# A change to a kernel

A Trainium2 kernel in Tile. Each change is traced through the code before it is run; then its result is given, and at the end why.

## The inputs

From the reference program:

~~~python
D_MODEL = 1024
BATCH = 1
SEQ = 256
DEPTH = 2
HEAD_DIM = 64
MLA_HEADS = 6
MLA_NOPE = 64
MLA_ROPE = 32
MLA_V = 64
MLA_QK = MLA_NOPE + MLA_ROPE
Q_LORA = 256
KV_LORA = 128
SWA_HEADS = 6
SWA_KV_HEADS = 2
SWA_GROUP = SWA_HEADS // SWA_KV_HEADS
WINDOW = 128
SB_HEADS = 4
BLOCK = 128
NUM_BUCKETS = 32
MAX_DISTANCE = 128
D_FF = 2816
ROPE_THETA = 10000.0
EPS = 1e-6
MLA_WIDTH = MLA_HEADS * MLA_V
SWA_WIDTH = SWA_HEADS * HEAD_DIM
SB_WIDTH = SB_HEADS * HEAD_DIM
D_MIX = MLA_WIDTH + SWA_WIDTH + SB_WIDTH
IN_SIZES = (Q_LORA, KV_LORA, MLA_ROPE,
            SWA_HEADS * HEAD_DIM, SWA_KV_HEADS * HEAD_DIM, SWA_KV_HEADS * HEAD_DIM,
            3 * SB_HEADS * HEAD_DIM)
D_IN = Q_LORA + KV_LORA + MLA_ROPE + (SWA_HEADS + 2 * SWA_KV_HEADS) * HEAD_DIM + 3 * SB_HEADS * HEAD_DIM
kernel_name = "hybrid_mla_swa_stickbreak_macaron"
_drawn_inputs = setup_inputs
def setup_inputs(seed: int = 0) -> dict:
    key = jax.random.key(seed)
    ks = jax.random.split(key, 24)
    f32 = jnp.float32
    def nrm(k, shape, scale):
        return jax.random.normal(k, shape, f32) * scale
    def gain(k, shape):
        return 1.0 + 0.1 * jax.random.normal(k, shape, f32)
    x = jax.random.normal(ks[0], (BATCH, SEQ, D_MODEL), f32)
    c = jax.random.normal(ks[1], (BATCH, D_MODEL), f32)
    offset = jax.random.randint(ks[2], (BATCH, 1), 0, 4096, dtype=jnp.int32)
    positions = offset + jnp.arange(SEQ, dtype=jnp.int32)[None, :]
    return {
        "x": x,
        "c": c,
        "positions": positions,
        "rel_bias": nrm(ks[3], (NUM_BUCKETS, SWA_HEADS), 0.5),
        "norm_g": gain(ks[4], (DEPTH, 3, D_MODEL)),
        "w_mod": nrm(ks[5], (DEPTH, D_MODEL, 9 * D_MODEL), 0.5 * D_MODEL ** -0.5),
        "b_mod": nrm(ks[6], (DEPTH, 9 * D_MODEL), 0.02),
        "w_ffn1_gu": nrm(ks[7], (DEPTH, D_MODEL, 2 * D_FF), D_MODEL ** -0.5),
        "w_ffn1_down": nrm(ks[8], (DEPTH, D_FF, D_MODEL), D_FF ** -0.5),
        "w_in": nrm(ks[9], (DEPTH, D_MODEL, D_IN), D_MODEL ** -0.5),
        "q_a_norm": gain(ks[10], (DEPTH, Q_LORA)),
        "kv_a_norm": gain(ks[11], (DEPTH, KV_LORA)),
        "w_uq": nrm(ks[12], (DEPTH, Q_LORA, MLA_HEADS * MLA_QK), Q_LORA ** -0.5),
        "w_ukv": nrm(ks[13], (DEPTH, KV_LORA, MLA_HEADS * (MLA_NOPE + MLA_V)), KV_LORA ** -0.5),
        "mla_q_norm": gain(ks[14], (DEPTH, MLA_QK)),
        "mla_k_norm": gain(ks[15], (DEPTH, MLA_QK)),
        "swa_q_norm": gain(ks[16], (DEPTH, HEAD_DIM)),
        "swa_k_norm": gain(ks[17], (DEPTH, HEAD_DIM)),
        "sinks": nrm(ks[18], (DEPTH, SWA_HEADS), 0.5),
        "out_norm": gain(ks[19], (DEPTH, D_MIX)),
        "w_out": nrm(ks[20], (DEPTH, D_MIX, D_MODEL), D_MIX ** -0.5),
        "w_ffn2_gu": nrm(ks[21], (DEPTH, D_MODEL, 2 * D_FF), D_MODEL ** -0.5),
        "w_ffn2_down": nrm(ks[22], (DEPTH, D_FF, D_MODEL), D_FF ** -0.5),
    }
def setup_inputs(seed=0):
    import zlib
    import numpy as np
    out = dict(_drawn_inputs(seed))
    spreads = {}
    factors = {'q_a_norm': 5.026,
     'mla_q_norm': 5.45,
     'mla_k_norm': 5.632,
     'swa_q_norm': 4.911,
     'swa_k_norm': 5.381,
     'sinks': 34.649}
    for name, (base, spread) in spreads.items():
        noise = np.random.default_rng([zlib.crc32(name.encode()), seed]).standard_normal(out[name].shape)
        drawn = base * np.exp(spread * noise) if base else spread * noise
        out[name] = __import__('jax').numpy.asarray(drawn.astype(out[name].dtype))
    for name, factor in factors.items():
        out[name] = (out[name] * factor).astype(out[name].dtype)
    return out
~~~

## The kernel

This version passes the check below. Parts that the changes do not touch are left out, as marked.

~~~python
from contextlib import ExitStack
import concourse.bass as bass
import concourse.tile as tile
from concourse import mybir
from concourse._compat import with_exitstack
F32 = mybir.dt.float32
F32R = mybir.dt.float32r
BF16 = mybir.dt.bfloat16
I32 = mybir.dt.int32
U8 = mybir.dt.uint8
AF = mybir.ActivationFunctionType
ALU = mybir.AluOpType
AX = mybir.AxisListType
P = 128
T = 256
D = 1024
KD = 8
DFF = 2816
NFF = DFF // P
EPS = 1e-6
NEG = -1e30
# ... lines 22 to 27 stand in the diff
         0.01, 0.0056234132, 0.0031622776, 0.0017782794, 0.001, 0.0005623413, 0.00031622776, 0.00017782794]
BUCKET_START = [1, 2, 3, 4, 5, 6, 7, 8, 9, 10, 11, 12, 13, 14, 15, 16, 19, 21, 24, 27, 31, 35, 40, 46, 52, 59, 67, 77,
                87, 99, 113]
def two_pi_parts():
    from fractions import Fraction
    import math
    v = Fraction("6.283185307179586476925286766559005768394338798750211641949889")
    out = []
    for _ in range(5):
        e = math.floor(math.log2(float(v)))
        q = Fraction(2) ** (e - 11)
        c = (v // q) * q
        out.append(float(c))
        v -= c
    return out
@with_exitstack
def trunk_kernel(ctx: ExitStack, tc: tile.TileContext, x, c, posc, positions, cols_in, row, w_mod, w_gu1, w_down1, w_in,
                 w_small, w_out, w_gu2, w_down2, out):
    nc = tc.nc
    ACT, DVE, POOL, PE, SP = nc.scalar, nc.vector, nc.gpsimd, nc.tensor, nc.sync
    const = ctx.enter_context(tc.tile_pool(name="const", bufs=1))
    res = ctx.enter_context(tc.tile_pool(name="res", bufs=1))
    raw_p = ctx.enter_context(tc.tile_pool(name="raw", bufs=NRAW))
    hl_p = ctx.enter_context(tc.tile_pool(name="hl", bufs=NHL))
    wk = ctx.enter_context(tc.tile_pool(name="wk", bufs=2))
    g_p = ctx.enter_context(tc.tile_pool(name="g", bufs=3))
    ps = ctx.enter_context(tc.tile_pool(name="ps", bufs=4, space=bass.MemoryType.PSUM))
    def pmm():
        return ps.tile([P, 512], F32, tag="mm", name="mm")
    def pacc():
        return ps.tile([P, 512], F32, tag="acc", name="acc")
    xT = res.tile([P, KD, T], F32, name="xT")
    xa = res.tile([P, KD, T], F32, name="xa")
    h_hi = res.tile([P, KD, T + 2], F32R, name="h_hi")
    h_lo = res.tile([P, KD, T + 2], F32R, name="h_lo")
    hh, hl = h_hi[:, :, 0:T], h_lo[:, :, 0:T]
# ... lines 64 to 70 left out
    ident = cols[:, 0:P]
    tri = cols[:, P:2 * P]
    freqs = cols[:, 256:272]
    c_ng = cols[:, 272:320].rearrange("p (l n r) -> p l n r", l=2, n=3)
    c_on = cols[:, 320:336].rearrange("p (l r) -> p l r", l=2)
    c_qa = cols[:, 336:340].rearrange("p (l r) -> p l r", l=2)
    c_kva = cols[:, 340:342]
    c_bm = cols[:, 342:486].rearrange("p (l v r) -> p l v r", l=2, v=9)
    c_mq = cols[:, 486:488]
    c_mk = cols[:, 488:490]
    c_sq = cols[:, 490:492]
# ... lines 82 to 90 stand in the diff
    ntriT = const.tile([P, P], F32, name="ntriT")
    ident_b = const.tile([P, P], BF16, name="ident_b")
    mq_b = const.tile([P, P], BF16, name="mq_b")
    mk_b = const.tile([P, P], BF16, name="mk_b")
    gtm = const.tile([P, P], U8, name="gtm")
    sel2 = const.tile([P, 2], F32, name="sel2")
    poc = const.tile([P, 2], I32, name="poc")
    rowb = const.tile([P, 140], F32, name="rowb")
    ropeg = rowb[:, 0:128].rearrange("p (l a d) -> p l a d", l=2, a=2)
    sink = rowb[:, 128:140].rearrange("p (l h) -> p l h", l=2)
# ... lines 101 to 115 stand in the diff
        DVE.tensor_scalar(ntriT, triT, -1.0, 1.0, op0=ALU.mult, op1=ALU.add)
        yield
    modc = const.tile([P, 2, 9, 8], F32, name="modc")
    def mod_finish(l, v, n, d):
        m = modc[:, l, v:v + n, d]
        DVE.tensor_tensor(m, m, c_bm[:, l, v:v + n, d], op=ALU.add)
        for i in range(v, v + n):
            m = modc[:, l, i, d]
            if i in (1, 4, 7):
                DVE.scalar_tensor_tensor(m, m, 1.0, c_ng[:, l, i // 3, d], op0=ALU.add, op1=ALU.mult)
# ... lines 126 to 129 left out
    def mod_load(l, v, d, nv, nd):
        m = raw_p.tile([P, 2, D], F32, tag="raw", name="mraw")
        src = w_mod[l].rearrange("(v d p) k -> p v d k", d=KD, p=P)
# ... lines 133 to 152 left out
    def unit(src, shape):
        raw, _ = load(src, shape)
        n = raw.shape[-1]
        his, los = [], []
        half = shape[0] // 2
        for i in range(2):
            hi = hl_p.tile([P, n // 2], F32R, tag="hi", name="hi")
            lo = hl_p.tile([P, n // 2], F32R, tag="lo", name="lo")
            r = raw[:, i * n // 2:(i + 1) * n // 2]
            ACT.activation(hi, r, AF.Copy)
            DVE.tensor_tensor(lo, r, hi.bitcast(F32), op=ALU.subtract)
            for t, v in ((hi, his), (lo, los)):
                t = t.rearrange("p (a b c) -> p a b c", b=shape[1], c=shape[2])
                v.extend(t[:, k, 0] if shape[1] == 1 else t[:, k] for k in range(half))
        return his, los
    def mm3(o, wh, wl, ah, al, start, stop):
        PE.matmul(o, wh, ah, start=start, stop=False)
        PE.matmul(o, wh, al, start=False, stop=False)
        PE.matmul(o, wl, ah, start=False, stop=stop)
    def token_scale(bank):
        sp = bank()
        for b in range(2):
            for i in range(2):
                PE.matmul(sp[:, b:b + 1], ssum[:, i, b * P:(b + 1) * P], ones[:, 0:1], start=i == 0, stop=i == 1)
        v = wk.tile([P, 2], F32, tag="nv", name="nv")
        DVE.tensor_scalar(v, sp[:, 0:2], 1.0 / D, EPS, op0=ALU.mult, op1=ALU.add)
        r = wk.tile([P, 2], F32, tag="nr", name="nr")
        POOL.tensor_tensor(r, v, nhalf[:, 0:2], op=ALU.pow)
        rb = bank()
        for b in range(2):
            PE.matmul(rb[:, b * P:(b + 1) * P], r[:, b:b + 1].to_broadcast([P, P]), ident, start=True, stop=True)
        return rb[:, 0:T]
# ... lines 185 to 190 left out
    def norm(l, n, rb):
        for d in range(KD):
            t = xa[:, d]
            sh = modc[:, l, 3 * n, d:d + 1]
            DVE.tensor_tensor(t, t, rb, op=ALU.mult)
            ACT.activation(hh[:, d], t, AF.Identity, bias=sh)
            DVE.scalar_tensor_tensor(hl[:, d], t, sh, hh[:, d].bitcast(F32), op0=ALU.add, op1=ALU.subtract)
    def residual(l, v, pair, psum, nxt):
# ... lines 199 to 210 left out
        DVE.tensor_tensor(hl[:, ds], xa[:, ds], hh[:, ds].bitcast(F32), op=ALU.subtract)
        sq = wk.tile([P, 2, T], F32, tag="sq", bufs=1, name="sq") if pair else ssum
        ACT.activation(sq, xT[:, ds], AF.Square)
        if pair:
            DVE.tensor_tensor(ssum, ssum, sq, op=ALU.add)
    def down(acc, w, acts, first):
        for i, (ah, al) in enumerate(acts):
            for d in range(KD):
                cs = slice(d * P, (d + 1) * P)
                mm3(acc[d // 2][:, (d % 2) * T:(d % 2 + 1) * T], w[0][i][:, cs], w[1][i][:, cs], ah, al,
# ... lines 221 to 229 stand in the diff
            for d, i in order:
                cs = slice((d % 4) * P, (d % 4 + 1) * P)
                mm3(acc[d // 2][:, (d % 2) * T:(d % 2 + 1) * T], w[0][i][:, cs], w[1][i][:, cs], *acts[i], False,
                    d % 2 == 1 and i == 3)
                if i == 3 and d % 2:
                    residual(l, v, d // 2, acc[d // 2], nxt)
    def ffn(l, n, wgu, wd, nxt, tick, plain=()):
        start = l == 0 and n == 0
        groups = [6] if start else []
# ... lines 239 to 244 stand in the diff
            ACT.activation(rsb, rb, AF.Copy)
            banks = [[pmm() for _ in range(2)] for _ in range(2)]
            for u in range(2):
                w = unit(wgu[f0 // 2, u].rearrange("p k c -> p (k c)"), (4, 2, 2 * P))
                for k in range(4):
                    kk = u * 4 + k
                    for t in range(2):
                        cs = slice(t * P, (t + 1) * P)
                        for a in range(2):
                            mm3(banks[t][a][:, 0:T + 2], w[0][k][:, a, cs], w[1][k][:, a, cs], h_hi[:, kk], h_lo[:, kk],
# ... lines 255 to 257 left out
            gt[f0 // 2] = g_p.tile([P, 2, 2, T], F32R, tag="g", name="g")
            for t in range(2):
                g = gt[f0 // 2][:, t]
                sc = wk.tile([P, 2], F32, tag="shc", name="shc")
                for a in range(2):
                    ACT.activation(sc[:, a:a + 1], banks[t][a][:, T:T + 1], AF.Copy)
                sg = wk.tile([P, T], F32, tag="sg", name="sg")
                DVE.tensor_tensor(sg, banks[t][0][:, 0:T], rsb, op=ALU.mult)
                ACT.activation(sg, sg, AF.Silu, bias=sc[:, 0:1])
                gg = wk.tile([P, T], F32, tag="gg", name="gg")
# ... lines 268 to 303 left out
        def up(f0, G):
            banks = up_first() if G == 6 else up_pair(f0)
            while len(gt) > 2:
                dn()
            for t in range(G):
                f = f0 + t
                if f % 2 == 0:
                    gt[f // 2] = g_p.tile([P, 2, 2, T], F32R, tag="g", name="g")
                g = gt[f // 2][:, f % 2]
                sg = wk.tile([P, T], F32, tag="sg", name="sg")
# ... lines 314 to 321 stand in the diff
                mod_tile(0, i, d, m[:, i])
            mod_finish(0, 0, 2, slice(d, d + 1))
            ACT.activation(xa[:, d], xa[:, d], AF.Identity, scale=modc[:, 0, 1, d:d + 1], bias=modc[:, 0, 0, d:d + 1])
            ACT.activation(hh[:, d], xa[:, d], AF.Copy)
            DVE.tensor_tensor(hl[:, d], xa[:, d], hh[:, d].bitcast(F32), op=ALU.subtract)
        acc = []
        def parts(j):
            g = gt.pop(j)
            return [(g[:, i, 0], g[:, i, 1]) for i in range(2)]
        def dn():
            j = min(gt)
            if not acc:
                acc.extend(pacc() for _ in range(4))
            drain(down(acc, unit(wd[j], (2, 1, D)), parts(j), j == 0))
            tick()
        f0 = 0
        for G in groups:
            if f0 == 0 and not start:
# ... lines 340 to 393 stand in the diff
        SP.dma_start(posi, positions.partition_broadcast(P))
        tab = bp.tile([P, 32, 6], F32, name="tab")
        SP.dma_start(tab.rearrange("p b h -> p (b h)"), row[:, 140:332].partition_broadcast(P))
        ph = bp.tile([P, 2, T], F32, name="ph")
        pc = bp.tile([P, 2, 2], F32, name="pc")
        ti = bp.tile([P, T], I32, name="ti")
        tj = bp.tile([P, 2], I32, name="tj")
        for i, (op, s) in enumerate(((ALU.arith_shift_right, 16), (ALU.bitwise_and, 65535))):
# ... lines 402 to 415 left out
        DVE.tensor_tensor(rel, rel, rl, op=ALU.add)
# ... lines 417 to 422 left out
        def select(lo, n, dst):
            if n == 2:
                ind = bp.tile([P, T], F32, tag="ind", bufs=2, name="ind")
                DVE.tensor_scalar(ind, relf, BUCKET_START[lo] - 0.5, None, op0=ALU.is_ge)
                for h in range(6):
                    ACT.activation(flat(dst)[:, h], ind, AF.Identity, bias=tab[:, lo, h:h + 1],
                                   scale=dt[:, lo // 2, h:h + 1])
                yield
                return
            yield from select(lo, n // 2, dst)
            other = bp.tile([P, 6, 2, P], F32, tag=f"lv{n}", name="other")
            yield from select(lo + n // 2, n // 2, other)
            mask = bp.tile([P, T], U8, tag="mask", bufs=2, name="mask")
            DVE.tensor_scalar(mask, relf, BUCKET_START[lo + n // 2 - 1] - 0.5, None, op0=ALU.is_ge)
            for g in range(2):
                DVE.copy_predicated(flat(dst)[:, 3 * g:3 * g + 3],
                                    mask.rearrange("p (o k) -> p o k", o=1).to_broadcast([P, 3, T]),
                                    flat(other)[:, 3 * g:3 * g + 3])
# ... lines 441 to 447 stand in the diff
    def weave(*chains):
        live = [[] for _ in chains]
        while any(c[0] for c in chains) or any(live):
            for (queue, width, steps), v in zip(chains, live):
                if queue and len(v) < width:
                    v.append(queue.pop(0))
                for g in list(v):
                    for _ in range(steps):
                        if next(g, 0) == 0:
                            v.remove(g)
                            break
    def drain(it):
        while True:
            try:
                next(it)
            except StopIteration as e:
                return e.value
    def attention(l, ap, aw, bg):
        def step(n):
            for _ in range(n):
                next(bg, None)
        wi = w_in[l]
# ... lines 470 to 473 left out
        def heads3(a):
            return a.rearrange("p (h d) -> p h d", h=3)
        def spread(a, n):
            return a.rearrange("p (h o) -> p h o", o=1).to_broadcast([P, a.shape[-1], n])
        def over_heads(a, n):
            return a.rearrange("p (o d) -> p o d", o=1).to_broadcast([P, n, a.shape[-1]])
        def natural(c0, n, nu, bank=pacc):
            if 2 * n <= 512:
                one = bank()
                banks = [one[:, 0:n], one[:, n:2 * n]]
            else:
                banks = [bank()[:, 0:n] for _ in range(2)]
            shared = 2 * n <= 512
            step = KD // nu
            for u in range(nu):
                wh, wl = unit(wi[:, c0 + u * step * n:c0 + (u + 1) * step * n], (step, 1, n))
                for k in range(step):
                    for b in range(2):
                        kk = u * step + k
                        ts = slice(b * P, (b + 1) * P)
                        mm3(banks[b], hh[:, kk, ts], hl[:, kk, ts], wh[k], wl[k],
                            kk == 0 and not (shared and b), kk == 7 and not (shared and not b))
# ... lines 496 to 520 stand in the diff
            for u in range(2):
                wh, wl = unit(wi[:, c0 + u * 4 * n * P:c0 + (u + 1) * 4 * n * P], (4, 1, n * P))
                for k0 in (0, 2):
                    for i in range(n):
                        for k in range(k0, k0 + 2):
                            kk = u * 4 + k
                            cs = slice(i * P, (i + 1) * P)
                            mm3(outs[i], wh[k][:, cs], wl[k][:, cs], hh[:, kk], hl[:, kk], kk == 0 and i % 2 == 0,
                                kk == 7 and (i % 2 == 1 or i == n - 1))
                    yield
            return outs
        def group_norm(gi, a, z):
            for b in range(2):
                jk = aw.tile([P, 384], F32, tag="pr", name="junk")
                ACT.activation(jk[:, 0:z - a], o_nat[:, b, a:z], AF.Square, accum_out=gss[:, b, gi:gi + 1])
            DVE.tensor_scalar(gv[:, :, gi], gss[:, :, gi], 1.0 / (z - a), EPS, op0=ALU.mult, op1=ALU.add)
            POOL.tensor_tensor(gr[:, :, gi], gv[:, :, gi], nhalf[:, 0:2], op=ALU.pow)
            for b in range(2):
                DVE.tensor_scalar(o_nat[:, b, a:z], o_nat[:, b, a:z], gr[:, b, gi:gi + 1], None, op0=ALU.mult)
            yield
            for d in range(a // P, z // P):
                tp = pmm()
                for b in range(2):
                    PE.transpose(tp[:, b * P:(b + 1) * P], o_nat[:, b, d * P:(d + 1) * P], ident)
                g = c_on[:, l, d:d + 1]
                mh, ml = mix[d]
# ... lines 547 to 587 stand in the diff
            DVE.tensor_tensor(ta, src, over_heads(tb[:, 0:32], n), op=ALU.mult)
# ... lines 589 to 620 stand in the diff
                qp = pacc()
                for k in range(2):
                    PE.matmul(qp[:, 0:288], cT[:, k, b * P:(b + 1) * P], wuq[:, k, hf * 288:(hf + 1) * 288],
                              start=k == 0, stop=k == 1)
                q3 = heads3(qp[:, 0:288])
                ACT.activation(qcat[:, b, hs, 0:64], q3[:, :, 0:64], AF.Copy)
                rope(qcat[:, b, hs, 64:96], q3[:, :, 64:96], ropet[:, l, 0, b], 3, "q")
# ... lines 628 to 637 stand in the diff
            DVE.tensor_scalar(rq[:, b], rq[:, b], lr[:, 0, b:b + 1], 96.0 ** -0.5, op0=ALU.mult, op1=ALU.mult)
        gq = ap.tile([P, 1], F32, name="gq")
        DVE.memset(gq, 1.0)
        DVE.tensor_tensor(gq[0:64], c_mq[0:64, l:l + 1], c_mk[0:64, l:l + 1], op=ALU.mult)
# ... lines 642 to 648 stand in the diff
                        PE.transpose(tp[0:96, (i * 2 + b) * P:(i * 2 + b + 1) * P], src[:, b, h2 * 2 + i], ident)
                o = dst[:, h2 * 2:h2 * 2 + 2].rearrange("p h t -> p (h t)")
                if dst is qT:
# ... lines 652 to 661 stand in the diff
            zz = ap.tile([P, 1536], F32, tag="s1", name="zz")
            sp = ap.tile([P, 1536], F32, tag="s2", name="spt")
            def scores(z, par, k0, n, closed):
                rr = slice(par * 64, (par + 1) * 64)
                for i in range(2):
                    PE.matmul(z[:, i * n:(i + 1) * n], cqk[rr, 2 + i, k0:k0 + P], cqk[rr, i, k0:T], start=i == 0,
                              stop=False)
                for i in range(2):
                    PE.matmul(z[:, i * n:i * n + P], ident_b, mk_b, start=False, stop=closed and i == 1)
# ... lines 671 to 680 left out
            for a in (0, 768):
                DVE.tensor_tensor(sp[:, a:a + 768], sp[:, a:a + 768], zz[:, a:a + 768], op=ALU.add)
            yield
            for (par, k0, n), a in zip(tiles, starts):
                z = pmm()
                scores(z, par, k0, n, False)
                if k0 == 0:
                    for i in range(2):
                        PE.matmul(z[:, i * T + P:(i + 1) * T], nones, sp[:, par * 256 + i * P:par * 256 + (i + 1) * P],
                                  start=False, stop=False)
                PE.matmul(z[:, 0:2 * n], ntri, sp[:, a:a + 2 * n], start=False, stop=True)
# ... lines 692 to 697 stand in the diff
                    h = par + 2 * i
                    hd = slice(h * 64, (h + 1) * 64)
                    a0 = zz[:, starts[2 + par] + i * T:starts[2 + par] + (i + 1) * T]
# ... lines 701 to 703 left out
                    PE.matmul(o0, a0[:, 0:P], vc[:, 0, hd], start=True, stop=True)
                    PE.matmul(o1, a0[:, P:T], vc[:, 0, hd], start=True, stop=False)
                    PE.matmul(o1, a1, vc[:, 1, hd], start=False, stop=True)
# ... lines 707 to 713 left out
        def swa_keys():
            ksv = yield from natural(9472, 256, 1)
            kn = aw.tile([P, 2, P], F32, tag="pU", name="kn")
            kss2 = ap.tile([P, 2, 2], F32, name="kss2")
            for b in range(2):
                for h in range(2):
                    jk = aw.tile([P, 64], F32, tag="jk", name="junk")
                    ACT.activation(jk, ksv[b][:, h * 64:(h + 1) * 64], AF.Square, accum_out=kss2[:, b, h:h + 1])
                ACT.activation(vs[:, b], ksv[b][:, P:2 * P], AF.Copy)
            kv2 = ap.tile([P, 4], F32, name="kv2")
            DVE.tensor_scalar(kv2, kss2.rearrange("p b h -> p (b h)"), 1.0 / 64, EPS, op0=ALU.mult, op1=ALU.add)
            rk2 = ap.tile([P, 4], F32, name="rk2")
            POOL.tensor_tensor(rk2, kv2, nhalf[:, 0:4], op=ALU.pow)
            yield
            for b in range(2):
                DVE.tensor_tensor(kn[:, b].rearrange("p (h d) -> p h d", h=2),
                                  ksv[b][:, 0:P].rearrange("p (h d) -> p h d", h=2),
                                  spread(rk2[:, 2 * b:2 * b + 2], 64), op=ALU.mult)
            tp = pacc()
            for b in range(2):
                PE.transpose(tp[:, b * P:(b + 1) * P], kn[:, b], ident)
            ACT.activation(ksT, tp[:, 0:T], AF.Copy)
            yield
# ... lines 737 to 741 left out
            sqs = ap.tile([P, 3, T], F32, tag="s3", name="sqs")
# ... lines 743 to 775 left out
            pr = aw.tile([P, 512], F32, tag="pr", name="pr")
# ... lines 777 to 803 left out
        def swa_group(b, s):
            rr = slice(s * 64, (s + 1) * 64)
            hs = slice(s * 3, s * 3 + 3)
            sb = aw.tile([P, 3, P], F32, tag="sb", name="sb")
# ... lines 808 to 826 left out
            pr = aw.tile([P, 512], F32, tag="pr", name="pr")
# ... lines 828 to 847 left out
            yield
            opv = pmm()
            for i in range(3):
                o = opv[:, i * 64:(i + 1) * 64]
                PE.matmul(o, pT3[:, i], vs[:, b, rr], start=True, stop=b == 0)
                if b:
                    PE.matmul(o, pU[:, i], vs[:, 0, rr], start=False, stop=True)
            DVE.tensor_tensor(heads3(o_nat[:, b, 384 + s * 192:384 + (s + 1) * 192]), heads3(opv[:, 0:192]),
                              spread(srs[:, b, hs], 64), op=ALU.mult)
# ... lines 857 to 872 stand in the diff
        for it in its:
            yield from it
    def ticker(*tasks):
        due = [0.0] * len(tasks)
        def tick():
            for i, (it, n) in enumerate(tasks):
                due[i] += n
                while due[i] >= 1:
                    next(it, None)
# ... lines 882 to 889 left out
    for l in range(DEPTH):
        if l == 0:
            with tc.tile_pool(name="bt", bufs=1) as bp:
# ... lines 893 to 895 left out
                drain(ms)
                drain(ts)
            ap = ctx.enter_context(tc.tile_pool(name="ap", bufs=1))
            aw = ctx.enter_context(tc.tile_pool(name="aw", bufs=2))
# ... lines 900 to 906 left out
        drain(ms)
# ... lines 908 to 911 left out
def _layout(np, a):
# ... lines 913 to 917 left out
    cols = np.concatenate([
        np.eye(128, dtype=np.float32), np.tril(np.ones((128, 128), np.float32)),
        np.tile(np.array(FREQS, np.float32), (128, 1)), tiles(f["norm_g"]), tiles(f["out_norm"]), tiles(f["q_a_norm"]),
        tiles(f["kv_a_norm"]), tiles(f["b_mod"]), pad(f["mla_q_norm"], 128).T, pad(f["mla_k_norm"], 128).T,
        np.tile(f["swa_q_norm"], (1, 2)).T, np.tile(f["swa_k_norm"], (1, 2)).T], axis=1)
    ropeg = np.stack([f["mla_q_norm"][:, 64:], f["mla_k_norm"][:, 64:]], axis=1)
# ... lines 924 to 926 left out
    def rows(w, order):
# ... lines 928 to 931 left out
        return np.concatenate([a, b], axis=1)
    def piece(w):
# ... lines 934 to 940 stand in the diff
    return [np.ascontiguousarray(v) for v in (
        f["x"][0].reshape(256, 8, 128).transpose(2, 1, 0), f["c"], f["positions"].reshape(2, 128).T, f["positions"], cols,
        row, f["w_mod"].transpose(0, 2, 1), gu(f["w_ffn1_gu"]), rows(f["w_ffn1_down"], ffn), w_in, w_small,
        rows(f["w_out"], [6, 7, 0, 1, 2, 3, 4, 5]), gu(f["w_ffn2_gu"]), rows(f["w_ffn2_down"], ffn))]
def _unlay(np, o):
    return np.ascontiguousarray(o.transpose(2, 1, 0).reshape(1, 256, 1024))
def kernel(**inputs):
# ... lines 948 to 954 left out
    for i, a in enumerate(_layout(_np, inputs)):
        arrays[f"in_{i}_dram"] = a
        args.append(nc.dram_tensor(f"in_{i}_dram", a.shape, _mybir.dt.from_np(a.dtype), kind="ExternalInput").ap())
    args.append(nc.dram_tensor("out_dram", (128, 8, 256), F32, kind="ExternalOutput").ap())
# ... lines 959 to 962 left out
~~~

## The check

Each version is built for the chip and then run in the instruction-level simulator with its race detector on. The run must end, and the outputs must be finite and agree with the reference within bounds. A version can fail by a data race, a semaphore race, a deadlock, NaN or inf, wrong values, a read of memory that it has not written, or a refusal by the build. The simulator fills memory that was never written with NaN and refuses most reads of bytes that still belong to an earlier tile. Tile gives a tile its slot at its first write; tiles of one tag take their slots in the order in which the code first writes them, while other ready work may be reordered; a deadlock over slots is found when the kernel is built. The race detector takes semaphore waits and drains, with what follows from them, as order. Queue order serves between TensorE's matmuls and transposes, except in the row-tile case below; on another engine it does not order a compute instruction's write after an earlier compute instruction's read, whatever the distance. It also counts as data races, when nothing orders them, two engines on one PSUM bank and 32-partition quadrant, reads included; two matmuls from different row tiles of one tiling mode into one bank and quadrant; and two Pool instructions in which different Q7 cores both read or both write the same 16 partitions, the cores being counted from each operand's start partition. A wait on an engine's compute instruction covers its earlier compute instructions. Most reads of SBUF or PSUM bytes last written under another tensor's name are refused, padding included.

## Change 1, to the kernel above

~~~diff
--- before.py
+++ after.py
@@ -22,6 +22,7 @@
 DEPTH = 2
 NCOL = 494
 PLAIN = ()
+MW, DS, SW = 2, 2, 2
 RM, RT, NRAW, NHL = 0.6, 2, 4, 5
 INV2PI = 0.15915494309189535
 FREQS = [1.0, 0.56234133, 0.31622776, 0.17782794, 0.1, 0.056234132, 0.031622775, 0.017782794,
@@ -82,9 +83,9 @@
     c_sk = cols[:, 492:494]
     ACT.activation(cond, cond, AF.Silu)
     ones = const.tile([P, P], F32, name="ones")
-    DVE.memset(ones, 1.0)
+    POOL.memset(ones, 1.0)
     nhalf = const.tile([P, 16], F32, name="nhalf")
-    DVE.memset(nhalf, -0.5)
+    POOL.memset(nhalf, -0.5)
     nones = const.tile([P, P], F32, name="nones")
     ntri = const.tile([P, P], F32, name="ntri")
     triT = const.tile([P, P], F32, name="triT")
@@ -101,15 +102,15 @@
     def masks():
         SP.dma_start(poc, posc)
         SP.dma_start(rowb, row[:, 0:140].partition_broadcast(P))
-        DVE.memset(nones, -1.0)
-        DVE.memset(sel2, 0.0)
-        DVE.memset(sel2[0:64, 0:1], 1.0)
-        DVE.memset(sel2[64:128, 1:2], 1.0)
-        DVE.tensor_scalar(ntri, tri, -1.0, None, op0=ALU.mult)
-        DVE.tensor_copy(ident_b, ident)
-        DVE.tensor_scalar(mq_b, tri, -1.0, -NEG, op0=ALU.add, op1=ALU.mult)
-        DVE.tensor_scalar(mk_b, tri, NEG, None, op0=ALU.mult)
-        DVE.tensor_scalar(gtm, tri, 0.5, None, op0=ALU.is_lt)
+        POOL.memset(nones, -1.0)
+        POOL.memset(sel2, 0.0)
+        POOL.memset(sel2[0:64, 0:1], 1.0)
+        POOL.memset(sel2[64:128, 1:2], 1.0)
+        POOL.tensor_scalar(ntri, tri, -1.0, None, op0=ALU.mult)
+        POOL.tensor_copy(ident_b, ident)
+        POOL.tensor_scalar(mq_b, tri, -1.0, -NEG, op0=ALU.add, op1=ALU.mult)
+        POOL.tensor_scalar(mk_b, tri, NEG, None, op0=ALU.mult)
+        POOL.tensor_scalar(gtm, tri, 0.5, None, op0=ALU.is_lt)
         tt_ps = pacc()
         PE.transpose(tt_ps[:, 0:P], tri, ident)
         DVE.tensor_copy(triT, tt_ps[:, 0:P])
@@ -221,9 +222,12 @@
                     first and i == 0 and d % 2 == 0, False)
                 if d % 4 == 3:
                     yield
-    def down_last(acc, src, acts, l, v, nxt):
+    def down_last(acc, src, acts, l, v, nxt, behind=()):
         for u in range(2):
-            w = unit(src[u], (4, 1, 512))
+            with ExitStack() as es:
+                for ins in behind:
+                    es.enter_context(tc.issue_after(ins))
+                w = unit(src[u], (4, 1, 512))
             ds = range(4 * u, 4 * u + 4)
             order = [(d, i) for i in range(3) for d in ds] + [(d, 3) for d in ds] if u == 0 else \
                 [(d, i) for d in ds for i in range(4)]
@@ -239,6 +243,7 @@
         while sum(groups) < NFF:
             groups.append(2)
         gt = {}
+        behind = [None, None]
         def up_unscaled(f0):
             rb = token_scale(pacc)
             rsb = wk.tile([P, T], F32, tag="rsb", bufs=1, name="rsb")
@@ -314,8 +319,8 @@
                 ACT.activation(sg, banks[t][:, 0:T], AF.Silu)
                 gg = wk.tile([P, T], F32, tag="gg", name="gg")
                 DVE.tensor_tensor(gg, sg, banks[t][:, T:2 * T], op=ALU.mult)
-                ACT.activation(g[:, 0], gg, AF.Copy)
-                DVE.tensor_tensor(g[:, 1], gg, g[:, 0].bitcast(F32), op=ALU.subtract)
+                behind[0] = ACT.activation(g[:, 0], gg, AF.Copy).ins
+                behind[1] = DVE.tensor_tensor(g[:, 1], gg, g[:, 0].bitcast(F32), op=ALU.subtract).ins
         def opening(d, m):
             DVE.tensor_tensor(xa[:, d], xT[:, d], rb0, op=ALU.mult)
             for i in range(2):
@@ -340,54 +345,65 @@
                 up_unscaled(f0)
             else:
                 up(f0, G)
-            while gt and 2 * (min(gt) + 1) <= min(f0, NFF - 4):
+            while gt and 2 * (min(gt) + 1) <= f0 - 2 * (f0 == NFF - 4) and min(gt) < NFF // 2 - 2:
                 dn()
             f0 += G
-        down_last(acc, wd[NFF // 2 - 2:], parts(NFF // 2 - 2) + parts(NFF // 2 - 1), l, 3 * n + 2, nxt)
+        down_last(acc, wd[NFF // 2 - 2:], parts(NFF // 2 - 2) + parts(NFF // 2 - 1), l, 3 * n + 2, nxt, behind)
     bias = const.tile([P, 6, 2, P], F32, name="bias")
     ropet = const.tile([P, 2, 2, 2, 64], F32, name="ropet")
     def rope_tables(rp):
-        if True:
-            n = [P, 2, 16]
-            pf = rp.tile([P, 2], F32, name="pf")
-            DVE.tensor_copy(pf, poc)
-            ang = rp.tile(n, F32, name="ang")
+        n = [P, 2, 16]
+        pf = rp.tile([P, 2], F32, name="pf")
+        DVE.tensor_copy(pf, poc)
+        ang = rp.tile(n, F32, name="ang")
+        for b in range(2):
+            POOL.tensor_scalar(ang[:, b], freqs, pf[:, b:b + 1], None, op0=ALU.mult)
+        kf = rp.tile(n, F32, name="kf")
+        ki = rp.tile(n, I32, name="ki")
+        ka = rp.tile(n, F32, name="ka")
+        kb = rp.tile(n, F32, name="kb")
+        kt = rp.tile(n, F32, name="kt")
+        r = rp.tile(n, F32, name="rr")
+        yield
+        DVE.tensor_scalar(kf, ang, INV2PI, None, op0=ALU.mult)
+        DVE.tensor_copy(ki, kf)
+        DVE.tensor_copy(kf, ki)
+        DVE.tensor_scalar(ka.bitcast(I32), kf.bitcast(I32), -4096, None, op0=ALU.bitwise_and)
+        POOL.tensor_tensor(kb, kf, ka, op=ALU.subtract)
+        src = ang
+        for cc in two_pi_parts():
+            for kk in (ka, kb):
+                POOL.tensor_scalar(kt, kk, -cc, None, op0=ALU.mult)
+                POOL.tensor_tensor(r, kt, src, op=ALU.add)
+                src = r
+        yield
+        DVE.tensor_scalar(kf, r, INV2PI, None, op0=ALU.mult)
+        DVE.tensor_copy(ki, kf)
+        DVE.tensor_copy(kf, ki)
+        for cc in two_pi_parts()[:4]:
+            POOL.tensor_scalar(kt, kf, -cc, None, op0=ALU.mult)
+            POOL.tensor_tensor(r, kt, r, op=ALU.add)
+        yield
+        PI = 3.1415925
+        POOL.tensor_scalar(r, r, PI, -PI, op0=ALU.min, op1=ALU.max)
+        cs = rp.tile([P, 2, 3, 16], F32, name="cs")
+        ar = rp.tile(n, F32, name="ar")
+        DVE.scalar_tensor_tensor(ar, r, -1.0, r, op0=ALU.mult, op1=ALU.max)
+        POOL.tensor_scalar(ar, ar, -1.0, 1.5707963267948966, op0=ALU.mult, op1=ALU.add)
+        ACT.activation(cs[:, :, 0], ar, AF.Sin)
+        ACT.activation(cs[:, :, 1], r, AF.Sin)
+        POOL.tensor_scalar(cs[:, :, 2], cs[:, :, 1], -1.0, None, op0=ALU.mult)
+        yield
+        for l in range(DEPTH):
             for b in range(2):
-                DVE.tensor_scalar(ang[:, b], freqs, pf[:, b:b + 1], None, op0=ALU.mult)
-            kf = rp.tile(n, F32, name="kf")
-            ki = rp.tile(n, I32, name="ki")
-            ka = rp.tile(n, F32, name="ka")
-            kb = rp.tile(n, F32, name="kb")
-            r = rp.tile(n, F32, name="rr")
-            parts = two_pi_parts()
-            src = ang
-            for _ in range(2):
-                DVE.tensor_scalar(kf, src, INV2PI, None, op0=ALU.mult)
-                DVE.tensor_copy(ki, kf)
-                DVE.tensor_copy(kf, ki)
-                DVE.tensor_scalar(ka.bitcast(I32), kf.bitcast(I32), -4096, None, op0=ALU.bitwise_and)
-                DVE.tensor_tensor(kb, kf, ka, op=ALU.subtract)
-                for cc in parts:
-                    for kk in (ka, kb):
-                        DVE.scalar_tensor_tensor(r, kk, -cc, src, op0=ALU.mult, op1=ALU.add)
-                        src = r
-            PI = 3.1415925
-            DVE.tensor_scalar(r, r, PI, -PI, op0=ALU.min, op1=ALU.max)
-            cs = rp.tile([P, 2, 2, 16], F32, name="cs")
-            ar = rp.tile(n, F32, name="ar")
-            DVE.scalar_tensor_tensor(ar, r, -1.0, r, op0=ALU.mult, op1=ALU.max)
-            DVE.tensor_scalar(ar, ar, -1.0, 1.5707963267948966, op0=ALU.mult, op1=ALU.add)
-            ACT.activation(cs[:, :, 0], ar, AF.Sin)
-            ACT.activation(cs[:, :, 1], r, AF.Sin)
-            for l in range(DEPTH):
-                for a in range(2):
-                    g1, g2 = ropeg[:, l, a, 0:16], ropeg[:, l, a, 16:32]
-                    for b in range(2):
-                        o = ropet[:, l, a, b]
-                        DVE.tensor_tensor(o[:, 0:16], cs[:, b, 0], g1, op=ALU.mult)
-                        DVE.tensor_tensor(o[:, 16:32], cs[:, b, 0], g2, op=ALU.mult)
-                        DVE.scalar_tensor_tensor(o[:, 32:48], cs[:, b, 1], -1.0, g2, op0=ALU.mult, op1=ALU.mult)
-                        DVE.tensor_tensor(o[:, 48:64], cs[:, b, 1], g1, op=ALU.mult)
+                def trig(i):
+                    return cs[:, b, i].rearrange("p (o d) -> p o d", o=1).to_broadcast([P, 2, 16])
+                o = ropet[:, l, :, b]
+                g1, g2 = ropeg[:, l, :, 0:16], ropeg[:, l, :, 16:32]
+                POOL.tensor_tensor(o[:, :, 0:16], trig(0), g1, op=ALU.mult)
+                POOL.tensor_tensor(o[:, :, 16:32], trig(0), g2, op=ALU.mult)
+                POOL.tensor_tensor(o[:, :, 32:48], trig(2), g2, op=ALU.mult)
+                POOL.tensor_tensor(o[:, :, 48:64], trig(1), g1, op=ALU.mult)
         yield
     def bias_table(bp):
         posi = bp.tile([P, T], I32, name="posi")
@@ -441,7 +457,7 @@
                 yield
         yield from select(0, 32, bias)
         mq = bp.tile([P, P], F32, name="mq")
-        DVE.tensor_scalar(mq, tri, -1.0, -NEG, op0=ALU.add, op1=ALU.mult)
+        POOL.tensor_scalar(mq, tri, -1.0, -NEG, op0=ALU.add, op1=ALU.mult)
         DVE.tensor_tensor(bias[:, :, 0], bias[:, :, 0],
                           mq.rearrange("p (o k) -> p o k", o=1).to_broadcast([P, 6, P]), op=ALU.add)
         yield
@@ -496,25 +512,15 @@
                     if k % 2:
                         yield
             return banks
-        def unscaled_keys(c0):
-            rb = token_scale(pmm)
-            rsb = wk.tile([P, T], F32, tag="rsb", bufs=1, name="rsb")
-            ACT.activation(rsb, rb, AF.Copy)
-            banks = [pacc() for _ in range(4)]
+        def unscaled(c0, widths, banks):
+            n = sum(widths)
             for u in range(2):
-                wh, wl = unit(wi[:, c0 + u * 16 * P:c0 + (u + 1) * 16 * P], (4, 1, 4 * P))
+                wh, wl = unit(wi[:, c0 + u * 4 * n:c0 + (u + 1) * 4 * n], (4, 1, n))
                 for k in range(4):
                     kk = u * 4 + k
-                    for i in range(4):
-                        cs = slice(i * P, (i + 1) * P)
-                        mm3(banks[i][:, 0:T + 2], wh[k][:, cs], wl[k][:, cs], h_hi[:, kk], h_lo[:, kk], kk == 0, kk == 7)
-            norm(l, 1, rsb)
-            for i in range(4):
-                sc = wk.tile([P, 2], F32, tag="shc", name="shc")
-                ACT.activation(sc, banks[i][:, T:T + 2], AF.Copy, scale=0.125 if i < 2 else 1.0)
-                t = wk.tile([P, T], F32, tag="sg", name="ct")
-                DVE.tensor_tensor(t, banks[i][:, 0:T], rsb, op=ALU.mult)
-                ACT.activation(cqk[:, i], t, AF.Identity, scale=0.125 if i < 2 else 1.0, bias=sc[:, 0:1])
+                    for i, m in enumerate(widths):
+                        cs = slice(i * P, i * P + m)
+                        mm3(banks[i][0:m, 0:T + 2], wh[k][:, cs], wl[k][:, cs], h_hi[:, kk], h_lo[:, kk], kk == 0, kk == 7)
         def transposed(c0, n):
             banks = [pacc() for _ in range((n + 1) // 2)]
             outs = [banks[i // 2][:, (i % 2) * T:(i % 2 + 1) * T] for i in range(n)]
@@ -547,41 +553,63 @@
                 ACT.activation(mh, tp[:, 0:T], AF.Copy, scale=g)
                 DVE.scalar_tensor_tensor(ml, tp[:, 0:T], g, mh.bitcast(F32), op0=ALU.mult, op1=ALU.subtract)
             yield
-        cqk = ap.tile([P, 4, T], F32, name="cqk")
-        unscaled_keys(0)
-        step(3)
-        lat = drain(natural(4096, 416, 2, pmm))
-        rawl = ap.tile([P, 2, 416], F32, tag="s3", name="rawl")
-        lss = ap.tile([P, 3, 2], F32, name="lss")
-        cT = ap.tile([P, 3, T], F32, tag="s4", name="cT")
-        for b in range(2):
-            ACT.activation(rawl[:, b], lat[b], AF.Copy)
-        for i in range(3):
-            tp = pmm()
-            for b in range(2):
-                PE.transpose(tp[:, b * P:(b + 1) * P], rawl[:, b, i * P:(i + 1) * P], ident)
-            g = c_qa[:, l, i:i + 1] if i < 2 else c_kva[:, l:l + 1]
-            ACT.activation(cT[:, i], tp[:, 0:T], AF.Copy, scale=g)
+        rb = token_scale(pacc)
+        rsb = wk.tile([P, T], F32, tag="rsb", bufs=1, name="rsb")
+        ACT.activation(rsb, rb, AF.Copy)
+        lat = [pmm() for _ in range(4)]
+        unscaled(0, (P, P, P, 32), lat)
         small = raw_p.tile([P, 2048], F32, tag="raw", name="small")[:, 0:1920]
         wuq = small[:, 0:1152].rearrange("p (k c) -> p k c", k=2)
         wukv = small[:, 1152:1920]
         SP.dma_start(small, w_small[l])
-        for b in range(2):
-            for i, (a, z) in enumerate(((0, 256), (256, 384), (384, 416))):
-                jk = aw.tile([P, 256], F32, tag="pr", name="junk")
-                ACT.activation(jk[:, 0:z - a], rawl[:, b, a:z], AF.Square, accum_out=lss[:, i, b:b + 1])
+        lsh = ap.tile([P, 4], F32, name="lsh")
+        lt = ap.tile([P, 3, T], F32, tag="s5", name="lt")
+        lsq = ap.tile([P, 3, T], F32, tag="s3", name="lsq")
+        cT = ap.tile([P, 3, T], F32, tag="s4", name="cT")
+        kpT = ap.tile([32, T], F32, name="kpT")
+        for i in (2, 0, 1):
+            g = c_qa[:, l, i:i + 1] if i < 2 else c_kva[:, l:l + 1]
+            ACT.activation(lsh[:, i:i + 1], lat[i][:, T:T + 1], AF.Copy)
+            DVE.tensor_tensor(lt[:, i], lat[i][:, 0:T], rsb, op=ALU.mult)
+            DVE.tensor_scalar(cT[:, i], lt[:, i], lsh[:, i:i + 1], g, op0=ALU.add, op1=ALU.mult)
+            ACT.activation(lsq[:, i], lt[:, i], AF.Square, bias=lsh[:, i:i + 1])
+        ACT.activation(lsh[0:32, 3:4], lat[3][0:32, T:T + 1], AF.Copy)
+        DVE.tensor_tensor(kpT, lat[3][0:32, 0:T], rsb[0:32], op=ALU.mult)
+        DVE.tensor_scalar(kpT, kpT, lsh[0:32, 3:4], None, op0=ALU.add)
+        kps = []
+        for b in range(2):
+            for hf in range(2):
+                kp = pmm()
+                PE.matmul(kp[:, 0:384], cT[:, 2, b * P:(b + 1) * P], wukv[:, hf * 384:(hf + 1) * 384], start=True,
+                          stop=True)
+                kps.append(heads3(kp[:, 0:384]))
+        ls = pacc()
+        for b in range(2):
+            ts = slice(b * P, (b + 1) * P)
+            for i in range(2):
+                PE.matmul(ls[:, b:b + 1], lsq[:, i, ts], ones[:, 0:1], start=i == 0, stop=i == 1)
+            PE.matmul(ls[:, 2 + b:3 + b], lsq[:, 2, ts], ones[:, 0:1], start=True, stop=True)
+            PE.transpose(ls[:, 8 + b * 32:8 + (b + 1) * 32], kpT[:, ts], ident[0:32, 0:32])
+        kpe = ap.tile([P, 2, 32], F32, name="kpe")
+        ACT.activation(kpe.rearrange("p b d -> p (b d)"), ls[:, 8:72], AF.Copy)
         lv = ap.tile([P, 2, 2], F32, name="lv")
-        DVE.tensor_scalar(lv[:, 0], lss[:, 0], 1.0 / 256, EPS, op0=ALU.mult, op1=ALU.add)
-        DVE.tensor_scalar(lv[:, 1], lss[:, 1], 1.0 / 128, EPS, op0=ALU.mult, op1=ALU.add)
+        DVE.tensor_scalar(lv[:, 0], ls[:, 0:2], 1.0 / 256, EPS, op0=ALU.mult, op1=ALU.add)
+        DVE.tensor_scalar(lv[:, 1], ls[:, 2:4], 1.0 / 128, EPS, op0=ALU.mult, op1=ALU.add)
         lr = ap.tile([P, 2, 2], F32, name="lr")
         POOL.tensor_tensor(lr, lv, nhalf[:, 0:4].rearrange("p (a b) -> p a b", a=2), op=ALU.pow)
         lr2 = ap.tile([P, 2, 2], F32, name="lr2")
-        DVE.tensor_tensor(lr2, lr, lr, op=ALU.mult)
+        DVE.scalar_tensor_tensor(lr2, lr, 1.0 / 96, lr, op0=ALU.mult, op1=ALU.mult)
+        kpss = ap.tile([P, 2], F32, name="kpss")
+        for b in range(2):
+            jk = aw.tile([P, 32], F32, tag="jk", name="junk")
+            ACT.activation(jk, kpe[:, b], AF.Square, accum_out=kpss[:, b:b + 1])
+        DVE.tensor_scalar(kpss, kpss, 1.0 / 96, EPS, op0=ALU.mult, op1=ALU.add)
         qcat = ap.tile([P, 1536], F32, tag="s1", name="qcat")[:, 0:1152].rearrange("p (b h d) -> p b h d", b=2, h=6)
         kcat = ap.tile([P, 1536], F32, tag="s2", name="kcat")[:, 0:1152].rearrange("p (b h d) -> p b h d", b=2, h=6)
         va = ap.tile([P, 2, 6, 64], F32, name="va")
         qss = ap.tile([P, 2, 6], F32, name="qss")
         kss = ap.tile([P, 2, 6], F32, name="kss")
+        ksq = ap.tile([P, 2, 6, 64], F32, tag="s5", name="ksq")
         def rope(dst, src, tb, n, nm):
             ta = aw.tile([P, n, 32], F32, tag="ropa" + nm, name="ropa")
             t2 = aw.tile([P, n, 32], F32, tag="ropb" + nm, name="ropb")
@@ -589,32 +617,22 @@
             DVE.tensor_tensor(t2[:, :, 0:16], src[:, :, 16:32], over_heads(tb[:, 32:48], n), op=ALU.mult)
             DVE.tensor_tensor(t2[:, :, 16:32], src[:, :, 0:16], over_heads(tb[:, 48:64], n), op=ALU.mult)
             DVE.tensor_tensor(dst, ta, t2, op=ALU.add)
-        for b in range(2):
-            kr = aw.tile([P, 1, 32], F32, tag="kr", name="kr")
-            rope(kr, rawl[:, b:b + 1, 384:416], ropet[:, l, 1, b], 1, "k")
-            kps = []
+        kv = ap.tile([P, 2, 6], F32, name="kv")
+        krs = []
+        for b in range(2):
+            for hf in range(2):
+                ACT.activation(ksq[:, b, hf * 3:hf * 3 + 3], kps[2 * b + hf][:, :, 0:64], AF.Square)
+            DVE.tensor_reduce(kss[:, b], ksq[:, b], axis=AX.X, op=ALU.add)
+            DVE.tensor_scalar(kv[:, b], kss[:, b], lr2[:, 1, b:b + 1], kpss[:, b:b + 1], op0=ALU.mult, op1=ALU.add)
+        rk = ap.tile([P, 2, 6], F32, name="rk")
+        POOL.tensor_tensor(rk.rearrange("p b h -> p (b h)"), kv.rearrange("p b h -> p (b h)"), nhalf[:, 0:12], op=ALU.pow)
+        for b in range(2):
+            krs.append(aw.tile([P, 1, 32], F32, tag="kr", name="kr"))
+            rope(krs[b], kpe[:, b:b + 1], ropet[:, l, 1, b], 1, "k")
+        for b in range(2):
             for hf in range(2):
                 hs = slice(hf * 3, hf * 3 + 3)
-                kp = pmm()
-                PE.matmul(kp[:, 0:384], cT[:, 2, b * P:(b + 1) * P], wukv[:, hf * 384:(hf + 1) * 384], start=True,
-                          stop=True)
-                k3 = heads3(kp[:, 0:384])
-                kps.append(k3)
-                sq = aw.tile([P, 3, 64], F32, tag="pr", name="ksq")
-                ACT.activation(sq, k3[:, :, 0:64], AF.Square)
-                DVE.tensor_reduce(kss[:, b, hs], sq, axis=AX.X, op=ALU.add)
-                ACT.activation(va[:, b, hs], k3[:, :, 64:128], AF.Copy, scale=lr[:, 1, b:b + 1])
-            kv = aw.tile([P, 6], F32, tag="kv", bufs=1, name="kv")
-            DVE.tensor_scalar(kv, kss[:, b], lr2[:, 1, b:b + 1], lss[:, 2, b:b + 1], op0=ALU.mult, op1=ALU.add)
-            DVE.tensor_scalar(kv, kv, 1.0 / 96, EPS, op0=ALU.mult, op1=ALU.add)
-            rk = aw.tile([P, 6], F32, tag="rk", bufs=1, name="rk")
-            POOL.tensor_tensor(rk, kv, nhalf[:, 0:6], op=ALU.pow)
-            rkn = aw.tile([P, 6], F32, tag="rkn", bufs=1, name="rkn")
-            DVE.tensor_scalar(rkn, rk, lr[:, 1, b:b + 1], None, op0=ALU.mult)
-            for hf in range(2):
-                hs = slice(hf * 3, hf * 3 + 3)
-                DVE.tensor_tensor(kcat[:, b, hs, 0:64], kps[hf][:, :, 0:64], spread(rkn[:, hs], 64), op=ALU.mult)
-            DVE.tensor_tensor(kcat[:, b, :, 64:96], kr.to_broadcast([P, 6, 32]), spread(rk, 32), op=ALU.mult)
+                ACT.activation(va[:, b, hs], kps[2 * b + hf][:, :, 64:128], AF.Copy, scale=lr[:, 1, b:b + 1])
         for b in range(2):
             for hf in range(2):
                 hs = slice(hf * 3, hf * 3 + 3)
@@ -628,10 +646,17 @@
                 sq = aw.tile([P, 3, 96], F32, tag="pr", name="qsq")
                 ACT.activation(sq, q3, AF.Square)
                 DVE.tensor_reduce(qss[:, b, hs], sq, axis=AX.X, op=ALU.add)
+        rkn = ap.tile([P, 2, 6], F32, name="rkn")
+        for b in range(2):
+            DVE.tensor_scalar(rkn[:, b], rk[:, b], lr[:, 1, b:b + 1], None, op0=ALU.mult)
+        for b in range(2):
+            for hf in range(2):
+                hs = slice(hf * 3, hf * 3 + 3)
+                DVE.tensor_tensor(kcat[:, b, hs, 0:64], kps[2 * b + hf][:, :, 0:64], spread(rkn[:, b, hs], 64), op=ALU.mult)
+            DVE.tensor_tensor(kcat[:, b, :, 64:96], krs[b].to_broadcast([P, 6, 32]), spread(rk[:, b], 32), op=ALU.mult)
         qv = ap.tile([P, 2, 6], F32, name="qv")
         for b in range(2):
-            DVE.tensor_scalar(qv[:, b], qss[:, b], lr2[:, 0, b:b + 1], 1.0 / 96, op0=ALU.mult, op1=ALU.mult)
-        DVE.tensor_scalar(qv, qv, EPS, None, op0=ALU.add)
+            DVE.tensor_scalar(qv[:, b], qss[:, b], lr2[:, 0, b:b + 1], EPS, op0=ALU.mult, op1=ALU.add)
         rq = ap.tile([P, 2, 6], F32, name="rq")
         POOL.tensor_tensor(rq, qv, nhalf[:, 0:12].rearrange("p (a b) -> p a b", a=2), op=ALU.pow)
         for b in range(2):
@@ -642,7 +667,7 @@
         qT = ap.tile([96, 6, T], F32, name="qT")
         kT = ap.tile([96, 6, T], F32, name="kT")
         for h2 in range(3):
-            for src, dst in ((kcat, kT), (qcat, qT)):
+            for src, dst in ((qcat, qT), (kcat, kT)):
                 tp = pmm()
                 for i in range(2):
                     for b in range(2):
@@ -652,10 +677,32 @@
                     ACT.activation(o, tp[0:96], AF.Copy, scale=gq[0:96])
                 else:
                     DVE.tensor_copy(o, tp[0:96])
-        cv = drain(natural(7424, 256, 1))
+        cqk = ap.tile([P, 4, T], F32, name="cqk")
+        banks = [pacc() for _ in range(4)]
+        unscaled(3328, (P, P, P, P), banks)
+        norm(l, 1, rsb)
+        for i in range(4):
+            sc = wk.tile([P, 2], F32, tag="shc", name="shc")
+            ACT.activation(sc, banks[i][:, T:T + 2], AF.Copy, scale=0.125 if i < 2 else 1.0)
+            t = wk.tile([P, T], F32, tag="sg", name="ct")
+            DVE.tensor_tensor(t, banks[i][:, 0:T], rsb, op=ALU.mult)
+            ACT.activation(cqk[:, i], t, AF.Identity, scale=0.125 if i < 2 else 1.0, bias=sc[:, 0:1])
+        step(1)
         vc = ap.tile([P, 2, T], F32, name="vc")
-        for b in range(2):
-            ACT.activation(vc[:, b], cv[b], AF.Copy)
+        done = set()
+        def values():
+            cv = yield from natural(7424, 256, 1)
+            for b in range(2):
+                ACT.activation(vc[:, b], cv[b], AF.Copy)
+            done.add("v")
+            yield
+        def after(need, it):
+            while not need <= done:
+                yield
+            yield from it
+        def mark(it, name):
+            yield from it
+            done.add(name)
         def stick():
             tiles = [(par, k0, T - k0) for k0 in (P, 0) for par in range(2)]
             starts = (0, 256, 512, 1024)
@@ -692,6 +739,8 @@
                 ACT.activation(zz[:, a:a + 2 * n], z[:, 0:2 * n], AF.Exp)
                 if par:
                     yield
+            while "v" not in done:
+                yield
             opc = pmm()
             for par in range(2):
                 for i in range(2):
@@ -857,16 +906,24 @@
             yield
         mla = [mla_group(0, 0, 3), mla_group(0, 3, 3), mla_group(1, 0, 2), mla_group(1, 2, 2), mla_group(1, 4, 2)]
         swa = [swa_group(b, s) for b in range(2) for s in range(2)]
-        weave((mla, 2, 1), ([stick()], 1, 1), ([swa_keys(), swa_queries()], 1, 1), ([bg], 1, 1))
-        mid = [ap.tile([P, 6, T], F32R, tag=t, name="mid") for t in ("s1", "s2")]
-        mix = {d: (mid[0][:, d - 2], mid[1][:, d - 2]) if 2 <= d < 6 else (hh[:, d], hl[:, d]) for d in range(KD)}
-        acc = [pacc() for _ in range(4)]
+        mix = {}
         def project():
+            mid = [ap.tile([P, 6, T], F32R, tag=t, name="mid") for t in ("s1", "s2")]
+            for d in range(KD):
+                mix[d] = (mid[0][:, d - 2], mid[1][:, d - 2]) if 2 <= d < 6 else (hh[:, d], hl[:, d])
             for n, (gi, a, z) in enumerate(((2, 768, 1024), (0, 0, 384))):
+                while n and "mla" not in done:
+                    yield
                 yield from group_norm(gi, a, z)
+                if n == 0:
+                    acc.extend(pacc() for _ in range(4))
                 w = unit(w_out[l, n], (2, 1, D))
                 yield from down(acc, w, [mix[6 - 6 * n + i] for i in range(2)], n == 0)
-        weave((swa, 2, 1), ([project()], 1, 1))
+        acc = []
+        mla[-1] = mark(mla[-1], "mla")
+        swa = [after({"k", "q"}, g) for g in swa]
+        weave((mla, MW, 1), ([mark(stick(), "sb")], 1, 1), ([mark(swa_keys(), "k"), mark(swa_queries(), "q"), values()], 1, DS),
+              (swa, SW, 1), ([after({"sb", "k", "q"}, project())], 1, 1), ([bg], 1, 1))
         drain(group_norm(1, 384, 768))
         down_last(acc, w_out[l, 2:4], [mix[d] for d in range(2, 6)], l, 5, (l, 2))
     def chain(*its):
@@ -934,7 +991,7 @@
         return w.reshape(2, -1, 128, w.shape[-1]).transpose(0, 2, 1, 3).reshape(2, 128, -1)
     wi = f["w_in"]
     qs = wi[:, :, 416:800].reshape(2, 1024, 2, 3, 64).transpose(0, 1, 3, 2, 4).reshape(2, 1024, 384)
-    w_in = np.concatenate([piece(v) for v in (wi[:, :, 1056:1568], wi[:, :, 0:416], wi[:, :, 1568:1824],
+    w_in = np.concatenate([piece(v) for v in (wi[:, :, 0:416], wi[:, :, 1056:1568], wi[:, :, 1568:1824],
                                               wi[:, :, 800:1056], qs)], axis=2)
     w_small = np.concatenate([piece(f["w_uq"]), piece(f["w_ukv"])], axis=2)
     ffn = list(range(22))
~~~

### Trace

1. The diff, in order.
   - Constants: `MW, DS, SW = 2, 2, 2`.
   - `ones` and `nhalf` memsets move from DVE to POOL.
   - `masks()`: `nones`, three `sel2` memsets, `ntri`, `ident_b`, `mq_b`, `mk_b` and `gtm` move to POOL.
   - `down_last`: takes `behind` and wraps `unit` in `tc.issue_after`.
   - `ffn`: the `behind` pair and the dn() loop bound change.
   - `rope_tables`: mostly on POOL, with `cs` widened to 3 and a new `kt`.
   - `bias_table`: `mq` moves to POOL.
   - `unscaled` replaces `unscaled_keys`, taking widths and banks.
   - Latents: computed transposed in four `mm` banks, with tags s3, s4 and s5, and new `lsh`, `kpT`, `kpe`, `kpss`.
   - K path: `kps` holds four `mm` tiles; `ksq`, `kv`, `rk`, `rkn` change.
   - `cqk` is computed later; `values`, `after` and `mark` are new; there is one weave.
   - Host: the column order of `w_in`.

2. `POOL.memset(ones, 1.0)` and `POOL.memset(nhalf, -0.5)`: fp32, SBUF, starting at partition 0, all 128 partitions. Core k writes 16k to 16k+15 in both. Nothing crosses cores, and later readers on PE and Pool depend on them through Tile. Closed.

3. The `masks` hunk, operand by operand. `ntri`, `ident_b`, `mq_b`, `mk_b` and `gtm` read `tri` or `ident`, both SBUF views of `cols`, so no PSUM reaches Pool. `tt_ps` is still read by DVE. Legal as to memory.

4. The sel2 lines:
   `POOL.memset(sel2, 0.0)`
   `POOL.memset(sel2[0:64, 0:1], 1.0)`
   `POOL.memset(sel2[64:128, 1:2], 1.0)`
   followed by `POOL.tensor_scalar(ntri, tri, -1.0, None, op0=ALU.mult)`.
   Which cores write which partitions, under the check's count from each operand's start partition? Full memset: core 0 on 0-15, core 4 on 64-79, core 7 on 112-127. `sel2[0:64]`: cores 0-3 on 0-63, the same owners. `sel2[64:128]`: the start is 64, so core 0 takes 64-79, core 1 80-95, core 2 96-111 and core 3 112-127. `ntri`: core 4 takes 64-79, up to core 7 on 112-127.
   So the third sel2 memset and its full-height neighbours have different cores writing the same 16-partition groups.

5. Does a dependency order them? Backward, the full `sel2` memset overlaps `sel2[64:128, 1:2]` in bytes, so Tile has a WAW edge there and may put a wait on it; such a wait also covers the earlier `nones`. Forward, `ntri`, `ident_b`, `mq_b`, `mk_b` and `gtm` are different tiles. They share no byte with `sel2`, so no edge leads from the sel2[64:128] memset to them. `ntri` waits at most on the DMA that filled `cols`, and that wait says nothing about an earlier Pool instruction. The Trainium skill's GPSIMD page states that consecutive Pool instructions are no barrier between cores: a core goes to N+1 as soon as its own share of N is done. Core 0 may be writing 64-79 of `sel2` while core 4 writes 64-79 of `ntri`. The check counts different cores writing the same 16 partitions as a race, without asking for equal bytes. A finding.

6. Could a schedule avoid it? The scheduler may place another ready Pool instruction after the sel2[64:128] memset, but the printed Pool instructions that write SBUF outside `sel2` (`ident_b`, `gtm`, the `ang` products, the pow calls on `[P, ..]`) all start at partition 0 and cover 128 partitions. Whichever of these comes next has cores 4-7 on the upper half. Only a wait or an explicit drain that covers that memset's completion would separate the pair, and no printed line between asks for one; the reader of `sel2` is in left-out lines. In the old text DVE issued these memsets, where partition shares do not exist.

7. `down_last` with `behind`: is a None entered? `behind` is filled in `up`. The last group at f0 = 20 always goes through `up`, since `up_unscaled` needs f0 == 0. Both entries are set, one ACT and one DVE, and both precede `unit` in program order, so the edges close no cycle.

8. The dn bound. At f0 = 18 (NFF - 4) the bound is 16, so min(gt) up to 7 is popped and {8, 9} stay. At f0 = 20, `up` adds 10, then 8 is popped (18 <= 20, 8 < 9); 9 is refused by `min(gt) < 9`. `parts(9) + parts(10)` find their entries. Three `g` slots hold 8, 9 and 10. Clean.

9. `rope_tables`: `kt`, `r` and `kb` are all partition-0 operands. `POOL.tensor_tensor(r, kt, r)` reads and writes core by core. `cs[:, :, 2]` is written by Pool from `cs[:, :, 1]`, which ACT wrote. `trig(0..2)` reads written slices. No upper-half start.

10. Latents. `unscaled(0, (P, P, P, 32), lat)`: n = 416, each unit 4*416 columns; the 32-wide block lands in `banks[3][0:32, 0:258]`, within 512 fp32. Its readers stay in `lat[3][0:32, ...]`. `w_in` has 0:416 first, so the next piece starts at 416*8 = 3328, and values at (416+512)*8 = 7424; both match.

11. `ls` bank: column b starts at i = 0 and accumulates at i = 1 before the next start, so no group is open across a clear. The two transposes use rows 0-31 only, a single row tile. ACT and DVE read after them, through Tile.

12. `mm` slots: `lat` takes 4, `kps` takes 4 after the lat reads, and all are released by the `va` and `kcat` reads that precede the `tp` tiles. The q path uses `pacc`. No slot cycle. The scale is kept: `lr2` carries 1/96, and `kpss` becomes its own /96 + EPS.

13. Weave: `values` sits behind keys and queries in a width-1 chain; `stick` polls "v"; `project` waits on sb, k and q, then on mla. `mid` reuses s1 and s2 only after stick is marked. Four `acc` tiles are taken after v has released its bank. The polls yield, so tracing ends.

14. Weighing. The arithmetic, slots and flags of steps 7 to 13 hold on the printed lines. Step 5 does not: the memset of `sel2[64:128, 1:2]` on Pool has cores 0-3 writing partitions 64-127, unordered against the next full-height Pool write by cores 4-7, and step 6 shows that reordering hardly helps. The forecast is a data race reported at the mask constants.

Verdict before the run: it fails with a data race (chance of passing: 14 in 100).

### Result

The version passed the check.

## Why change 1 passed

A near version was refused by the build:

~~~text
ValueError: I-768: Engine Pool is invalid for TensorScalarPtr instruction. Must be DVE. A scalar_tensor_tensor runs only on the Vector engine (DVE), and the compiler refuses the program. Use nc.vector.scalar_tensor_tensor
  line 307, in up_pair: tick()
  line 934, in tick: next(it, None)
  line 927, in chain: yield from it
  line 375, in rope_tables: POOL.scalar_tensor_tensor(r, kk, -cc, src, op0=ALU.mult, op1=ALU.add)
~~~

From that version to this one (the hunks that bear on the fault; 3 others are left out):

~~~diff
--- before.py
+++ after.py
@@ -363,4 +363,5 @@
         ka = rp.tile(n, F32, name="ka")
         kb = rp.tile(n, F32, name="kb")
+        kt = rp.tile(n, F32, name="kt")
         r = rp.tile(n, F32, name="rr")
         yield
@@ -373,5 +374,6 @@
         for cc in two_pi_parts():
             for kk in (ka, kb):
-                POOL.scalar_tensor_tensor(r, kk, -cc, src, op0=ALU.mult, op1=ALU.add)
+                POOL.tensor_scalar(kt, kk, -cc, None, op0=ALU.mult)
+                POOL.tensor_tensor(r, kt, src, op=ALU.add)
                 src = r
         yield
@@ -380,14 +382,16 @@
         DVE.tensor_copy(kf, ki)
         for cc in two_pi_parts()[:4]:
-            POOL.scalar_tensor_tensor(r, kf, -cc, r, op0=ALU.mult, op1=ALU.add)
+            POOL.tensor_scalar(kt, kf, -cc, None, op0=ALU.mult)
+            POOL.tensor_tensor(r, kt, r, op=ALU.add)
         yield
         PI = 3.1415925
         POOL.tensor_scalar(r, r, PI, -PI, op0=ALU.min, op1=ALU.max)
-        cs = rp.tile([P, 2, 2, 16], F32, name="cs")
+        cs = rp.tile([P, 2, 3, 16], F32, name="cs")
         ar = rp.tile(n, F32, name="ar")
-        POOL.scalar_tensor_tensor(ar, r, -1.0, r, op0=ALU.mult, op1=ALU.max)
+        DVE.scalar_tensor_tensor(ar, r, -1.0, r, op0=ALU.mult, op1=ALU.max)
         POOL.tensor_scalar(ar, ar, -1.0, 1.5707963267948966, op0=ALU.mult, op1=ALU.add)
         ACT.activation(cs[:, :, 0], ar, AF.Sin)
         ACT.activation(cs[:, :, 1], r, AF.Sin)
+        POOL.tensor_scalar(cs[:, :, 2], cs[:, :, 1], -1.0, None, op0=ALU.mult)
         yield
         for l in range(DEPTH):
@@ -399,5 +403,5 @@
                 POOL.tensor_tensor(o[:, :, 0:16], trig(0), g1, op=ALU.mult)
                 POOL.tensor_tensor(o[:, :, 16:32], trig(0), g2, op=ALU.mult)
-                POOL.scalar_tensor_tensor(o[:, :, 32:48], trig(1), -1.0, g2, op0=ALU.mult, op1=ALU.mult)
+                POOL.tensor_tensor(o[:, :, 32:48], trig(2), g2, op=ALU.mult)
                 POOL.tensor_tensor(o[:, :, 48:64], trig(1), g1, op=ALU.mult)
         yield
~~~

The easiest place to break was `rope_tables` on Pool. The near version issued `POOL.scalar_tensor_tensor` on four lines there, and the build stopped at the one for `r` from `kk`: a scalar_tensor_tensor "runs only on the Vector engine (DVE)". That rule comes from the message.

The passing version writes `POOL.tensor_scalar(kt, kk, -cc, None, op0=ALU.mult)` and `POOL.tensor_tensor(r, kt, src, op=ALU.add)`, does the same for `kf`, and moves `ar` to `DVE.scalar_tensor_tensor`. It fills `cs[:, :, 2]` with the negated sine, so `trig(2)` times `g2` needs one multiply.

The split costs no accuracy in the first reduction. The mask `-4096` leaves `ka` 12 significant bits, `kb` holds the remainder, and `two_pi_parts` floors each constant to 12 bits, so a product fits 24 bits and rounds nowhere. Every `kt` access on Pool starts at partition 0, so each core keeps its own partitions.

For the sel2 memset the pass shows only that no race was reported. Whether Tile added a wait after it, or the detector did not count the pair, is not shown by the printed lines. The near version was refused at build, so its run order is not run.

On a chip. No chip run of this version is shown, and a pass in the simulator leaves that open.

The trace in hindsight. Steps 5 and 6 went wrong. They took `POOL.memset(sel2[64:128, 1:2], 1.0)` to be unordered against the next full-height Pool write because `ntri` shares no byte with `sel2`. The count of cores was right, and the hazard is real, but step 5 inferred that no wait exists from Tile's byte dependencies alone, and step 6 supposed that no other wait could fall between. The pass contradicts the forecast of a reported race; the printed code does not show the mechanism, so the forecast should have stayed a possibility and not been ranked as decided.

Step 9 asked only about start partitions and writers. It never checked which operations Pool may issue, although `POOL.tensor_scalar(kt, kk, -cc, None, op0=ALU.mult)` followed by an add stands where the old text had one DVE operation, and `ar` stayed `DVE.scalar_tensor_tensor`. That asymmetry pointed at the engine rule. It also skipped the rounding of the split product, which the 12-bit parts settle. The recounts in steps 8 and 10 hold.

To carry over. When work moves from DVE to Pool, check each operation against the engines that may issue it. A Pool operand that starts at partition 64 is a reason to look for a wait, not proof that none is there.
